# A change to a kernel

A Trainium2 kernel in Tile. Each change is traced through the code before it is run; then its result is given, and at the end why.

## The inputs

From the reference program:

~~~python
D_MODEL = 1024
BATCH = 1
SEQ = 1024
DEPTH = 1
S5_WIDTH = D_MODEL // 2
S5_GROUP = 16
S5_GROUPS = S5_WIDTH // S5_GROUP
S5_STATE = 64
ATTN_HEADS = 8
HEAD_DIM = 64
ATTN_WIDTH = ATTN_HEADS * HEAD_DIM
Q_BLOCK = 128
FFN_HIDDEN = int(math.ceil(8 * D_MODEL / 3 / 256)) * 256
N_ADA = 6
RMS_EPS = 1e-6
IN_SIZES = (S5_WIDTH, ATTN_WIDTH, ATTN_WIDTH, ATTN_WIDTH, D_MODEL, D_MODEL)
IN_SPLITS = tuple(int(s) for s in np.cumsum(IN_SIZES)[:-1])
IN_WIDTH = int(sum(IN_SIZES))
kernel_name = "hybrid_s5_stickbreaking_adaln_block"
_drawn_inputs = setup_inputs
def setup_inputs(seed: int = 0) -> dict:
    key = jax.random.key(seed)
    ks = jax.random.split(key, 26)
    f32 = jnp.float32
    D, L, G, P, GS = D_MODEL, DEPTH, S5_GROUPS, S5_STATE, S5_GROUP
    def nrm(k, shape, s):
        return jax.random.normal(k, shape, f32) * s
    return {
        "x": nrm(ks[0], (BATCH, SEQ, D), 1.0),
        "c": nrm(ks[1], (BATCH, D), 1.0),
        "w_ada": nrm(ks[2], (L, D, N_ADA * D), 0.1 * D ** -0.5),
        "b_ada": nrm(ks[3], (L, N_ADA * D), 0.1),
        "norm1_g": 1.0 + nrm(ks[4], (L, D), 0.01),
        "w_in": nrm(ks[5], (L, D, IN_WIDTH), D ** -0.5),
        "lam_re": -0.5 + nrm(ks[6], (L, G, P), 0.01),
        "lam_im": jnp.pi * jnp.arange(P, dtype=f32)[None, None, :] + nrm(ks[7], (L, G, P), 0.01),
        "log_dt": jax.random.uniform(ks[8], (L, G), f32, math.log(1e-3), math.log(1e-1)),
        "b_re": nrm(ks[9], (L, G, P, GS), (2.0 * GS) ** -0.5),
        "b_im": nrm(ks[10], (L, G, P, GS), (2.0 * GS) ** -0.5),
        "c_re": nrm(ks[11], (L, G, GS, P), (2.0 * P) ** -0.5),
        "c_im": nrm(ks[12], (L, G, GS, P), (2.0 * P) ** -0.5),
        "d_skip": nrm(ks[13], (L, G, GS), 1.0),
        "w_glu": nrm(ks[14], (L, S5_WIDTH, S5_WIDTH), S5_WIDTH ** -0.5),
        "b_glu": nrm(ks[15], (L, S5_WIDTH), 0.02),
        "w_a": nrm(ks[16], (L, S5_WIDTH, D), S5_WIDTH ** -0.5),
        "w_b": nrm(ks[17], (L, ATTN_WIDTH, D), ATTN_WIDTH ** -0.5),
        "w_o": nrm(ks[18], (L, D, D), D ** -0.5),
        "norm2_g": 1.0 + nrm(ks[19], (L, D), 0.01),
        "w_ffn_gate": nrm(ks[20], (L, D, FFN_HIDDEN), D ** -0.5),
        "w_ffn_up": nrm(ks[21], (L, D, FFN_HIDDEN), D ** -0.5),
        "w_ffn_down": nrm(ks[22], (L, FFN_HIDDEN, D), FFN_HIDDEN ** -0.5),
        "norm_f_g": 1.0 + nrm(ks[23], (D,), 0.01),
    }
def setup_inputs(seed=0):
    import zlib
    import numpy as np
    out = dict(_drawn_inputs(seed))
    spreads = {}
    factors = {'norm1_g': 8.0,
     'lam_re': 64.0,
     'lam_im': 64.0,
     'log_dt': 64.0,
     'b_re': 64.0,
     'b_im': 64.0,
     'c_re': 64.0,
     'c_im': 64.0,
     'd_skip': 2.8,
     'w_glu': 8.0,
     'b_glu': 64.0,
     'norm2_g': 32.291,
     'norm_f_g': 32.829}
    for name, (base, spread) in spreads.items():
        noise = np.random.default_rng([zlib.crc32(name.encode()), seed]).standard_normal(out[name].shape)
        drawn = base * np.exp(spread * noise) if base else spread * noise
        out[name] = __import__('jax').numpy.asarray(drawn.astype(out[name].dtype))
    for name, factor in factors.items():
        out[name] = (out[name] * factor).astype(out[name].dtype)
    return out
~~~

## The kernel

This version passes the check below. Parts that the changes do not touch are left out, as marked.

~~~python
import math
from contextlib import ExitStack
import concourse.bass as bass
import concourse.tile as tile
from concourse import mybir
from concourse._compat import with_exitstack
from concourse.masks import make_identity
F32 = mybir.dt.float32
F32R = mybir.dt.float32r
I32 = mybir.dt.int32
AF = mybir.ActivationFunctionType
ALU = mybir.AluOpType
PSUM = bass.MemoryType.PSUM
# ... lines 14 to 22 left out
class S5:
    def __init__(self, tc, pool, work, psum, ident, lam_reT, lam_imT, log_dtT, b_re, b_im, c_re, c_im, d_skip):
        self.tc, self.nc = tc, tc.nc
        self.pool, self.work, self.psum, self.ident = pool, work, psum, ident
# ... lines 27 to 64 left out
        return self.work.tile([128, 16], F32, name="tmp", bufs=24)
    def steps(self):
        pool, work, tmp = self.pool, self.work, self.tmp
        lre, lim, ldt = self.rows
        v = self.nc.vector
        tt, ts, stt = v.tensor_tensor, v.tensor_scalar, v.scalar_tensor_tensor
        dt, ar, th, n, r = (tmp() for _ in range(5))
        self.vexp(dt, ldt, tmp)
        tt(ar, lre, dt, ALU.mult)
# ... lines 74 to 79 stand in the diff
            for k in (TP1, TP2, TP3):
                stt(th, n, -k, th, ALU.mult, ALU.add)
        reduce(n, th)
        yield
        names = ("ang", "an", "aw", "sa", "ca")
        ang, an, w, s, c = (work.tile([128, 16, 8], F32, name=k, bufs=1) for k in names)
        v.tensor_copy(ang[:, :, 0], th)
        for k in range(7):
            ts(ang[:, :, k + 1], th, 8.0 * 2 ** k, None, ALU.mult)
        reduce(an, ang)
        ph = ang
        ts(ph, ang, 0.5, None, ALU.mult)
        tt(w, ph, ph, ALU.mult)
        yield
        ts(s, w, 1.0 / math.factorial(13), None, ALU.mult)
# ... lines 95 to 100 stand in the diff
        ts(c, c, 1.0, None, ALU.add)
        yield
        s2 = an
        self.wr = wr = pool.tile([128, 16, 8], F32, name="wr")
        self.wi = wi = pool.tile([128, 16, 8], F32, name="wi")
        tt(s2, s, s, ALU.mult)
        ts(wr, s2, -2.0, 1.0, ALU.mult, ALU.add)
        stt(wi, s, 2.0, c, ALU.mult, ALU.mult)
        s2, cn, sn = s2[:, :, 0], wr[:, :, 0], wi[:, :, 0]
        self.lpr = lpr = pool.tile([128, 16, 9], F32, name="lpr")
        self.lpi = lpi = pool.tile([128, 16, 9], F32, name="lpi")
        t1 = work.tile([128, 16, 9], F32, name="lpt1", bufs=1)
        t2 = work.tile([128, 16, 9], F32, name="lpt2", bufs=1)
        v.memset(lpr[:, :, 0:1], 1.0)
        v.memset(lpi[:, :, 0:1], 0.0)
        tt(lpr[:, :, 1], r, cn, ALU.mult)
        tt(lpi[:, :, 1], r, sn, ALU.mult)
        for a in (1, 2, 4):
            b = [128, 16, a]
            self.cmul(v, lpr[:, :, a + 1:2 * a + 1], lpi[:, :, a + 1:2 * a + 1],
                      lpr[:, :, 1:a + 1], lpi[:, :, 1:a + 1],
                      lpr[:, :, a:a + 1].broadcast_to(b), lpi[:, :, a:a + 1].broadcast_to(b),
# ... lines 123 to 127 left out
        yield
        nr, d, zr, zi, q = tmp(), tmp(), tmp(), tmp(), tmp()
        ni = lpi[:, :, 1]
        tt(q, r, s2, ALU.mult)
        stt(nr, q, -2.0, r, ALU.mult, ALU.add)
        ts(nr, nr, -1.0, None, ALU.add)
# ... lines 134 to 146 left out
        yield
    def load(self):
# ... lines 149 to 151 left out
        nc.sync.dma_start(out=self.br, in_=b_re.rearrange("o (r g) p i -> (o g p) r i", g=2))
        nc.sync.dma_start(out=self.bi, in_=b_im.rearrange("o (r g) p i -> (o g p) r i", g=2))
        self.cl = []
        for srcs in ((c_re, c_im), (c_im, c_re)):
            cl = work.tile([128, 4, 2, 64], F32, name="cl", bufs=2)
            for k, src in enumerate(srcs):
                nc.sync.dma_start(out=cl[:, :, k], in_=src.rearrange("o (t g) i p -> (o g i) t p", t=4))
            self.cl.append(cl)
        self.dsk = pool.tile([32, 16], F32, name="dsk")
# ... lines 161 to 168 stand in the diff
        self.bbi = bbi = pool.tile([128, 16, 16], F32, name="bbi")
        sh = [128, 16, 16]
        self.cmul(v, bbr, bbi, br, bi, zr.unsqueeze(2).broadcast_to(sh), zi.unsqueeze(2).broadcast_to(sh), t1, t2)
        self.bst = bst = pool.tile([128, 16, 2, 16], F32, name="bst")
        self.A = A = pool.tile([128, 16, 2, 9], F32, name="A")
        self.B = B = pool.tile([128, 16, 2, 9], F32, name="B")
# ... lines 175 to 186 stand in the diff
            ps = self.psum.tile([128, 512], F32, name="tp")
            for t in range(4):
                nc.tensor.transpose(ps[:, 128 * t:128 * t + 128], cl[:, t].rearrange("p a b -> p (a b)"), self.ident)
            nc.scalar.copy(dst.rearrange("p g i -> p (g i)"), ps)
        self.dT = pool.tile([16, 32], F32, name="dT")
        ps = self.psum.tile([128, 512], F32, name="tp")
        nc.tensor.transpose(ps[0:16, 0:32], self.dsk, self.ident[0:32, 0:32])
        nc.vector.tensor_copy(self.dT, ps[0:16, 0:32])
    def phases(self):
# ... lines 196 to 207 left out
    def inject(self, m):
        nc, work, v = self.nc, self.work, self.nc.vector
        r0 = slice(4 * m, 4 * m + 4)
        er, ei = (work.tile([128, 4, 8, 16], F32, name="e", bufs=2) for _ in range(2))
        p1, p2 = (work.tile([128, 4, 4, 16], F32, name=k, bufs=1) for k in ("p1", "p2"))
        nc.scalar.copy(er[:, :, 7], self.bbr[:, r0])
        nc.scalar.copy(ei[:, :, 7], self.bbi[:, r0])
        for n in (1, 2, 4):
            src, dst = slice(8 - n, 8), slice(8 - 2 * n, 8 - n)
            sh = [128, 4, n, 16]
            self.cmul(v, er[:, :, dst], ei[:, :, dst], er[:, :, src], ei[:, :, src],
                      self.lpr[:, r0, n:n + 1].unsqueeze(3).broadcast_to(sh),
                      self.lpi[:, r0, n:n + 1].unsqueeze(3).broadcast_to(sh),
                      p1[:, :, :n], p2[:, :, :n])
        inj = work.tile([128, 2, 4, 128], F32, name="inj")
        for k, e in ((0, er), (1, ei)):
            ps = self.psum.tile([128, 512], F32, name="s5a")
            for r in range(4):
                nc.tensor.transpose(ps[:, 128 * r:128 * r + 128], e[:, r].rearrange("p j i -> p (j i)"), self.ident)
            nc.scalar.copy(inj[:, k].rearrange("p r q -> p (r q)"), ps)
        self.inj = inj
    def outputs(self, m):
        nc, work = self.nc, self.work
        v, gp = nc.vector, nc.gpsimd
        g0 = slice(8 * m, 8 * m + 8)
        o = work.tile([128, 8, 9, 16], F32, name="o")
        A = self.A.rearrange("p r g e -> p (r g) e")
        B = self.B.rearrange("p r g e -> p (r g) e")
        for h in range(2):
# ... lines 237 to 242 left out
            v.tensor_tensor(ot, cs, B[:, gs].unsqueeze(3).broadcast_to(sh), ALU.mult)
            v.tensor_tensor(os, cb, A[:, gs].unsqueeze(3).broadcast_to(sh), ALU.mult)
            v.tensor_tensor(os, os, ot, ALU.add)
        rt = work.tile([16, 8, 128], F32, name="rt", bufs=1)
        bst = self.bst.rearrange("p r g i -> p (r g) i")
        for h in range(2):
            ps = self.psum.tile([128, 512], F32, name="s5a")
            for q in range(4):
                g = 4 * h + q
                nc.tensor.matmul(ps[0:16, 128 * q:128 * q + 128], lhsT=bst[:, 8 * m + g],
                                 rhs=o[:, g, 0:8].rearrange("p e i -> p (e i)"), start=True, stop=True)
            nc.scalar.copy(rt[:, 4 * h:4 * h + 4].rearrange("p g q -> p (g q)"), ps[0:16])
        dd = work.tile([16, 8, 16], F32, name="dd", bufs=1)
        sh = [16, 8, 16]
        v.tensor_tensor(dd, self.ident[0:16, 0:16].unsqueeze(1).broadcast_to(sh),
                        self.dT[:, g0].unsqueeze(2).broadcast_to(sh), ALU.mult)
        v.tensor_tensor(rt[:, :, 0:16], rt[:, :, 0:16], dd, ALU.add)
        tz = work.tile([128, 8, 128], F32, name="tz")
        gp.memset(tz, 0.0)
        for j in range(8):
            eng = nc.sync if j % 2 else nc.scalar
            eng.dma_start(out=tz[16 * j:16 * j + 16, :, 16 * j:128], in_=rt[:, :, 0:128 - 16 * j])
        self.o, self.tz = o, tz
    def run(self, m, u_src, y_dst, more):
# ... lines 267 to 309 left out
        for hf in range(2):
# ... lines 311 to 317 left out
            nc.scalar.copy(y[:, 4 * hf:4 * hf + 4].rearrange("p g c -> p (g c)"), p)
# ... lines 319 to 323 left out
P = 128
KT = 8
# ... lines 326 to 330 left out
GB = 2
# ... lines 332 to 353 left out
    def tile(self, shape, dtype, name=None):
        pool, tag, *bufs = self.pools[self.n % len(self.pools)]
        self.n += 1
        return pool.tile(shape, dtype, name=tag, bufs=bufs[0] if bufs else None)
class Again:
    def __init__(self, tiles):
        self.tiles, self.n = tiles, 0
    def tile(self):
        self.n += 1
        return self.tiles[self.n % len(self.tiles)]
# ... lines 364 to 366 left out
class Block:
    def __init__(self, tc, ins, out):
        self.tc, self.nc = tc, tc.nc
        self.i, self.out = ins, out
        self.turn = self.turn4 = 0
    def pool(self, name, bufs=1, space=None, side="left"):
# ... lines 373 to 375 left out
    def weight(self, src, scale=None, lo_eng=None, hi_eng=None, first=None, ring=None):
# ... lines 377 to 384 left out
        if scale is not None:
            sv = st.rearrange("p (a b) -> p a b", b=src.shape[-1]) if len(src.shape) == 3 else st
            nc.gpsimd.tensor_tensor(sv, sv, scale, ALU.mult)
        if hi_eng is None:
            nc.scalar.copy(h, st)
# ... lines 390 to 393 left out
    def next_ring(self):
        self.turn += 1
        return self.wring[(self.turn - 1) % len(self.wring)]
    def operand(self, a, b=None, op=None, tiles=None, add=None, lo=None, stage=None):
# ... lines 398 to 406 left out
        nc.scalar.copy(h, a)
        self.last_lo = (lo or nc.vector).tensor_tensor(l, a, h.bitcast(F32), ALU.subtract)
        return h, l
    def rstd(self, pool, ss, n):
        nc = self.nc
        v, y, a = (pool.tile([P, n], F32, name=x) for x in ("rv", "ry", "ra"))
        nc.vector.tensor_scalar(v, ss, 1.0 / 1024.0, 1e-6, ALU.mult, ALU.add)
        self.after(nc.scalar.activation(y, v, AF.Ln), self.fence)
        nc.scalar.activation(y, y, AF.Exp, scale=-0.5)
        nc.vector.tensor_tensor(a, y, y, ALU.mult)
        nc.vector.tensor_tensor(a, a, v, ALU.mult)
        nc.vector.tensor_scalar(a, a, -0.5, 1.5, ALU.mult, ALU.add)
        nc.vector.tensor_tensor(y, y, a, ALU.mult)
        return y
    def rstd_s(self, ss, y, h, b=None):
        act = self.nc.scalar.activation
        b, bh = b or (self.eps[:, 0:1], self.eps[:, 1:2])
        self.after(act(y, ss, AF.Ln, bias=b, scale=1.0 / 1024.0), self.fence)
        self.root = act(y, y, AF.Exp, scale=-0.5)
        act(h, ss, AF.Identity, bias=bh, scale=-0.5 / 1024.0)
        self.nc.scalar.mul(h, h, y)
        act(h, h, AF.Identity, bias=self.eps[:, 2:3], scale=y)
        self.nc.scalar.mul(y, y, h)
        return y
    def rstd_p(self, ss, y, h, b=None):
        act, ts = self.nc.scalar.activation, self.nc.gpsimd.tensor_scalar
        b, bh = b or (self.eps[:, 0:1], self.eps[:, 1:2])
        act(y, ss, AF.Ln, bias=b, scale=1.0 / 1024.0)
        act(y, y, AF.Exp, scale=-0.5)
        ts(h, ss, -0.5 / 1024.0, bh, ALU.mult, ALU.add)
        ts(h, h, y, y, ALU.mult, ALU.mult)
        ts(y, h, 1.5, y, ALU.add, ALU.mult)
# ... lines 439 to 447 left out
    def consts(self, const):
        nc, i = self.nc, self.i
        self.cond = const.tile([P, KT], F32, name="cond")
        nc.sync.dma_start(out=self.cond, in_=i["c"].rearrange("o (p k) -> (o p) k", k=KT))
        nc.scalar.activation(self.cond, self.cond, AF.Silu)
        self.exp_ln()
        self.ident = const.tile([P, P], F32, name="ident")
        make_identity(nc, self.ident)
        self.ones_r = const.tile([P, P], F32R, name="ones")
        nc.vector.tensor_scalar(self.ones_r, self.ident, 0.0, 1.0, ALU.mult, ALU.add)
        self.ones = self.ones_r.bitcast(F32)
    def rows(self, const):
        nc, i = self.nc, self.i
        self.rows_ = rows = const.tile([P, P], F32, name="rows")
        self.ld = ld = const.tile([16, 2], F32, name="ld")
# ... lines 463 to 468 left out
    def small(self, const, pp):
        nc, rows = self.nc, self.rows_
        nc.vector.tensor_copy(rows[0:16].rearrange("p (a b) -> p a b", a=2), self.ld.unsqueeze(2).broadcast_to([16, 2, 64]))
        self.cols = const.tile([P, P], F32, name="cols")
        ps = pp.tile([P, 512], F32, name="mm")
        nc.tensor.transpose(ps[:, 0:P], rows, self.ident)
        nc.vector.tensor_copy(self.cols, ps[:, 0:P])
    def start(self, const, up, s5p):
        nc, i = self.nc, self.i
        E = mybir.EngineType
        ss = const.tile([P, KT], F32, name="ss1")
        x_v = i["x"].rearrange("o (t p) d -> p (o t) d", p=P)
        w_v = i["w_ada"].rearrange("o (p k) n -> (o p) k n", k=KT)
        u_v = i["w_in"][0].rearrange("(k p) n -> p k n", p=P)
        self.hT = [[self.PA.tile([P, 2, 512], F32R, name="pa") for _ in range(KT)], []]
        with self.pool("s0", 1, side="right") as sp, self.pool("s0a", 1, side="right") as ap, self.pool("s5t", 1, side="right") as st, \
                self.pool("s0p", 1, PSUM) as pp, self.pool("s0t", 2, PSUM) as tp, self.pool("s0x", 1, PSUM) as xp, self.pool("s0m", 2, PSUM) as mp, \
                self.tc.manual_schedule(engines={E.PE, E.Activation, E.DVE, E.Pool, E.SP}):
            x = [None] * KT
            ps = pp.tile([P, 2, KT], F32, name="adap")
            mod = const.tile([P, 2, KT], F32, name="mod1")
            G = const.tile([P, KT], F32, name="G1")
            ws, us, ada, turned = [None] * 4, [None] * 4, {}, {}
            def load(h):
                for t in range(4 * h, 4 * h + 4):
                    x[t] = sp.tile([P, 1024], F32, name="x", bufs=KT)
                    nc.sync.dma_start(out=x[t], in_=x_v[:, t])
            def u_load(a):
                self.turn += 1
                ring = self.wring[a] if a < 3 else (ap, "u3h", "u3l", self.wring[0][3], "ws", 2)
                pool, ht, lt, spool, stag, sbufs = ring
                w = spool.tile([P, 1024], F32, name=stag, bufs=sbufs)
                nc.sync.dma_start(out=w.rearrange("p (k n) -> p k n", n=512), in_=u_v[:, 2 * a:2 * a + 2, 0:512])
                us[a] = w, pool.tile([P, 1024], F32R, name=ht), pool.tile([P, 1024], F32R, name=lt)
            def u_split(a):
                w, h, l = us[a]
                nc.scalar.copy(h, w)
                nc.vector.tensor_tensor(l, w, h.bitcast(F32), ALU.subtract)
                ws[a] = self.w3((h, l), 512)
            def ada_load(g):
                ada[g] = []
                for q in range(2):
                    for a in range(2):
                        w = self.PB.tile([P, 4, 256], F32, name="pb")
                        n = 1024 * q + 256 * g
                        self.last_ada = nc.sync.dma_start(out=w, in_=w_v[:, 4 * a:4 * a + 4, n:n + 256])
                        ada[g].append(w)
            def ada_products(g):
                t = xp.tile([P, 512], F32, name="mm")
                for q in range(2):
                    for k in range(KT):
                        self.ada_mm(t[:, 256 * q:256 * q + 256], k, ada[g][2 * q + k // 4][:, k % 4])
                ada[g] = ap.tile([P, 512], F32, name="acc", bufs=2)
                nc.scalar.copy(ada[g], t)
            def ada_sums(g):
                for q in range(2):
                    for j in range(2):
                        c = 256 * q + P * j
                        nc.tensor.matmul(ps[:, q, 2 * g + j:2 * g + j + 1], lhsT=ada[g][:, c:c + P], rhs=self.ones[:, 0:1], start=True, stop=True)
                s = slice(2 * g, 2 * g + 2)
# ... lines 529 to 559 stand in the diff
                    for m in ms:
                        for n, (a, b) in enumerate(((0, 0), (1, 0), (0, 1))):
                            nc.tensor.matmul(acc[m], lhsT=ws[k // 2][a][:, k % 2, P * m:P * m + P], rhs=self.hT[h][k][:, b], start=k + n == 0, stop=k + n == KT + 1)
            def store(h, m):
                u = up.tile([P, 8, 64], F32, name="us", bufs=4)
                self.upin = (nc.vector.tensor_copy if m % 2 else nc.scalar.copy)(u, acc[m].rearrange("p (c j) -> p j c", j=8))
# ... lines 566 to 590 stand in the diff
                modulate(0, k + 1)
# ... lines 592 to 622 stand in the diff
                    modulate(1, 1)
# ... lines 624 to 642 stand in the diff
        n = kts * 3
        j = 0
        for k in range(kts):
            for a, b in PRODUCTS:
                self.nc.tensor.matmul(ps, lhsT=w[a][:, k], rhs=act[h][k][:, b], start=(j == 0), stop=(j == n - 1))
                j += 1
    def w3(self, w, n=P):
        return [t.rearrange("p (k n) -> p k n", n=n) for t in w]
    def u_weight(self, a, ring=None):
        src = self.i["w_in"][0].rearrange("(k p) n -> p k n", p=P)[:, 2 * a:2 * a + 2, 0:512]
        return self.w3(self.weight(src, lo_eng=self.nc.gpsimd, ring=ring), 512)
    def v_proj(self, vp):
        nc = self.nc
        src = self.i["w_in"][0].rearrange("(k p) n -> p k n", p=P)
        for c in range(2):
            ws = [self.w3(self.weight(src[:, 4 * a:4 * a + 4, 1536 + 256 * c:1792 + 256 * c], first=self.last_ada), 256) for a in range(2)]
            for t in range(KT):
                ps = self.mm.tile([P, 512], F32, name="mm")
                j = 0
                for k in range(KT):
# ... lines 663 to 667 left out
                (nc.vector.tensor_copy if t % 2 else nc.scalar.copy)(v, ps[:, 0:256])
                nc.sync.dma_start(out=self.vD[P * t:P * t + P, 256 * c:256 * c + 256], in_=v)
    def gate(self, g, m, gp, first=None, ring=None, mm=None):
        nc = self.nc
        w = self.w3(self.weight(self.in_cols(2048 + 1024 * g + P * m), first=first, ring=ring, hi_eng=g and nc.gpsimd or None, lo_eng=g and nc.gpsimd or None))
        for h in range(2):
            ps = (mm or self.mm).tile([P, 512], F32, name="mm")
            self.project(ps, w, h, self.hT)
            st = gp.tile([P, 512], F32, name="gst")
            if h:
                nc.vector.tensor_copy(st, ps)
            else:
                nc.scalar.copy(st, ps)
            nc.sync.dma_start(out=self.gD[g, P * m:P * m + P, 512 * h:512 * h + 512], in_=st)
    def qk_proj(self, hp, qp, kp, first):
        nc = self.nc
        q, k = qp.tile([P, 1024], F32, name="q"), kp.tile([P, 1024], F32, name="k")
        for c0, t in ((512, q), (1024, k)):
            w = self.w3(self.weight(self.in_cols(c0 + P * hp), first=first, lo_eng=nc.gpsimd, ring=self.wring[0]))
            for h in range(2):
                ps = self.mm.tile([P, 512], F32, name="mm")
                self.project(ps, w, h, self.hT)
                s = slice(512 * h, 512 * h + 512)
                if t is q:
                    nc.scalar.activation(t[:, s], ps, AF.Copy, scale=0.125)
# ... lines 693 to 709 left out
    def fillers(self, qk, qp, kp, gp):
# ... lines 711 to 720 left out
        for j, (n, i) in enumerate(jobs):
# ... lines 722 to 726 left out
            for h in range(2):
                s = slice(512 * h, 512 * h + 512)
                ps = self.mm.tile([P, 512], F32, name="mm")
                c = 0
                for k in range(KT):
                    for a, b in PRODUCTS:
                        self.pinned(ps, lhsT=loaded[j][a][:, k], rhs=self.hT[h][k][:, b], start=c == 0, stop=c == 23)
                        c += 1
                        if c == 24:
                            if n == "q":
                                nc.scalar.activation(t[:, s], ps, AF.Copy, scale=0.125)
                            elif n == "k":
                                nc.vector.tensor_copy(t[:, s], ps)
                            else:
                                st = gp.tile([P, 512], F32, name="gst")
                                (nc.vector.tensor_copy if h else nc.scalar.copy)(st, ps)
                                nc.sync.dma_start(out=self.gD[1, P * i:P * i + P, s], in_=st)
                        yield
    def scores(self, u, qk, work):
# ... lines 746 to 764 left out
        else:
            nc.scalar.copy(a, z)
        nc.scalar.activation(st, a, AF.Abs)
        nc.scalar.activation(st, st, AF.Exp, scale=-1.0)
        nc.scalar.activation(st, st, AF.Ln, bias=1.0)
# ... lines 770 to 772 left out
    def sums(self, u, work):
# ... lines 774 to 776 left out
        r = self.accp.tile([P, 2, 512], F32, name="acc")
# ... lines 778 to 787 left out
        if kb:
            g.row = self.rows.tile()
            nc.scalar.copy(g.row[0:1, :, c], r[0:1, :, fs])
# ... lines 791 to 795 left out
    def values(self, u, out):
# ... lines 797 to 801 left out
        if kb == 0:
            self.nc.scalar.copy(out[:, 512 * u.Q:512 * u.Q + 512], g.av)
    def attention(self, qk, qp, kp, vp, op, gp, work):
# ... lines 805 to 807 left out
        for n in range(RWB):
            t = work.tile([P, 2, 512], F32R, name=f"row{n}")
            nc.vector.tensor_scalar(t.rearrange("p a (b c) -> p (a b) c", c=P), self.ident.unsqueeze(1).broadcast_to([P, 8, P]), 0.0, None, ALU.mult)
# ... lines 811 to 817 left out
        fill = self.fillers(qk, qp, kp, gp)
        def some(n):
            for _ in range(n):
                next(fill, None)
        V = None
        for i in range(-LOOK, len(units) + 1):
# ... lines 824 to 826 left out
            if i > 0:
                u = units[i - 1]
                if u.group.av is None:
                    if u.Q == 0:
                        V = vp.tile([P, KT, P], F32, name="V")
# ... lines 832 to 834 left out
                    u.group.av = self.avp.tile([P, 512], F32, name="mm")
# ... lines 836 to 844 left out
    def ada_rest(self, n, ap, first, bufs=ARB):
        nc, i = self.nc, self.i
        w_v = i["w_ada"].rearrange("o (p k) n -> (o p) k n", k=KT)
        acc = ap.tile([P, 512], F32, name="acc")
        for k in range(0, KT, AK):
            w = ap.tile([P, AK, 512], F32, name="aw", bufs=bufs)
            self.after(nc.sync.dma_start(out=w, in_=w_v[:, k:k + AK, 512 * n:512 * n + 512]), first)
            for j in range(AK):
                cj = self.cond[:, k + j:k + j + 1]
                if k + j == 0:
                    nc.vector.tensor_scalar(acc, w[:, j], cj, None, ALU.mult)
                else:
                    nc.vector.scalar_tensor_tensor(acc, w[:, j], cj, acc, ALU.mult, ALU.add)
        nc.sync.dma_start(out=self.aD[:, n - 4], in_=acc)
# ... lines 859 to 871 left out
    def ada_cols(self, const, tp, pp):
        nc = self.nc
        ps = pp.tile([P, 512], F32, name="pa")
        for a in range(2):
            t = tp.tile([P, 1024], F32, name="ac")
            nc.sync.dma_start(out=t.rearrange("p (a b) -> p a b", a=2), in_=self.aD[:, 2 + 2 * a:4 + 2 * a])
            for k in range(KT):
                nc.tensor.matmul(ps[:, 8 * a + k:8 * a + k + 1], lhsT=t[:, P * k:P * k + P], rhs=self.ones[:, 0:1], start=True, stop=True)
        self.mod2 = const.tile([P, 16], F32, name="mod2")
        self.G2 = const.tile([P, KT], F32, name="G2")
        nc.vector.tensor_tensor(self.mod2, ps[:, 0:16], self.cols[:, 88:104], ALU.add)
        nc.vector.scalar_tensor_tensor(self.G2, self.mod2[:, 8:16], 1.0, self.cols[:, 56:64], ALU.add, ALU.mult)
    def split(self, hi, lo, src, eng=None):
        self.nc.scalar.copy(hi, src)
        (eng or self.nc.vector).tensor_tensor(lo, src, hi.bitcast(F32), ALU.subtract)
    def glu(self, yp_, y2p, tp):
# ... lines 888 to 899 left out
        for c in range(2):
            w = self.w3(self.weight(src[:, :, 256 * c:256 * c + 256]), 256)
            for m in (2 * c, 2 * c + 1):
                wm = [t[:, :, P * (m % 2):P * (m % 2) + P] for t in w]
                for h in range(2):
                    s = slice(512 * h, 512 * h + 512)
                    ps = self.mm.tile([P, 512], F32, name="mm")
                    self.project(ps, wm, h, self.halves(yp), 4)
                    sg = tp.tile([P, 512], F32, name="sg", bufs=3)
                    self.sig = nc.scalar.activation(sg, ps, AF.Sigmoid, bias=self.cols[:, 112 + m:113 + m])
# ... lines 910 to 913 left out
    def branch_a(self, y2p, tp, ap):
        nc, i = self.nc, self.i
        src = i["w_a"][0].rearrange("(k p) n -> p k n", p=P)
        for c in range(4):
# ... lines 918 to 920 left out
            for m in (2 * c, 2 * c + 1):
                for h in range(2):
# ... lines 923 to 926 left out
                    ps = self.mm.tile([P, 512], F32, name="mm")
# ... lines 928 to 931 left out
    def branch_b(self, ops, const, tp, pa, spare, g1):
        nc, i = self.nc, self.i
        mg = [[pool.tile([P, 2, 512], F32R, name=n) for _ in range(KT)] for pool, n in ((self.PA, "pa"), (self.PB, "pb"))]
        src = i["w_b"][0].rearrange("(k p) n -> p k n", p=P)
        ws = [self.w3(self.weight(src[:, :, 0:256]), 256)]
        for c in range(4):
            if c == 1:
                self.ada_row(g1, 0, tp, pa, ("ac", "pa"))
            if c == 2:
                self.ada_cols(const, tp, pa)
# ... lines 942 to 965 left out
    def pieces(self, i, a, b, pool, tag, stage=None):
        out = []
        for j in range(2):
            flat = lambda t: t.rearrange("p a b -> p (a b)")
            tiles = tuple(pool.tile([P, 1024], F32R, name=tag) for _ in range(2))
            out.append(self.operand(flat(a[j]), b and flat(b[j]), SIGN_B[i], tiles, self.nc.vector, self.nc.vector, stage))
        return lambda p, k: out[k // 2][p][:, 512 * (k % 2):512 * (k % 2) + 512]
    def wo_product(self, ps, t, ks, mg, ws):
        for k in ks:
            for j, (a, b) in enumerate(PRODUCTS):
                self.nc.tensor.matmul(ps, lhsT=mg[t // 4][k][:, a, P * (t % 4):P * (t % 4) + P], rhs=ws[k // 2][b][:, k % 2],
                                      start=k + j == 0, stop=k + j == KT + 1)
    def attend_out(self, mg, g1, const, tp, pp, tpp):
        nc, i = self.nc, self.i
        mod, G = self.mod2, self.G2
        self.eps = const.tile([P, 19], F32, name="eps")
# ... lines 982 to 986 left out
        for c in range(2):
            cs = slice(512 * c, 512 * c + 512)
            gc = g1[:, cs].unsqueeze(1).broadcast_to([P, 2, 512])
            ws = [self.w3(self.weight(src[:, 2 * a:2 * a + 2, cs], scale=gc), 512) for a in range(4)]
            for t in range(KT if c == 0 else 0):
# ... lines 992 to 994 left out
            for t in range(KT):
                if c or t > 3:
                    ps[t] = pp.tile([P, 512], F32, name="wo")
                    self.wo_product(ps[t], t, range(KT), mg, ws)
                elif t == 0:
                    for tt in range(4):
                        ps[tt] = tpp.tile([P, 512], F32, name="tq")
                    for k in range(KT):
# ... lines 1003 to 1008 left out
                if t % 4 == 0:
                    f = [[self.F.tile([P, 2, 512], F32, name=f"f{y}") for _ in range(2)] for y in range(2)]
                xh = self.rp.tile([P, 1024], F32, name="row") if t % 4 == 3 else tp.tile([P, 1024], F32, name="xh")
                xhs.append(xh)
                ss = const.tile([P, 1], F32, name="ss2", bufs=2)
                nc.scalar.activation(xh, x1[t], AF.Square, accum_out=ss)
                r = self.rstd_s(ss, *(const.tile([P, 1], F32, name=n, bufs=2) for n in ("r2", "h2")))
                nc.scalar.mul(xh, x1[t], r)
                if t % 2 == 0:
                    continue
                for k in range(0, KT, 2):
                    q = tpp.tile([P, 512], F32, name="tq").rearrange("p (k t) -> p k t", k=2)
                    s = slice(P * (t % 4 - 1), P * (t % 4 - 1) + 256)
                    for kk in range(2):
                        for tt in range(2):
                            nc.tensor.transpose(q[:, kk, P * tt:P * tt + P], xhs[t - 1 + tt][:, P * (k + kk):P * (k + kk) + P], self.ident)
                        o = f[k // 4][k % 4 // 2][:, kk, s]
                        G_, m_ = G[:, k + kk:k + kk + 1], mod[:, k + kk:k + kk + 1]
                        if kk:
                            nc.vector.tensor_scalar(o, q[:, kk], G_, m_, ALU.mult, ALU.add)
                        else:
                            nc.scalar.activation(o, q[:, kk], AF.Identity, bias=m_, scale=G_)
                if t == 3:
                    b11, b21 = f
                    self.B = {2: self.pieces(2, b11, None, self.PA, "pa")}
# ... lines 1034 to 1036 left out
    def ffn(self, const, tp):
# ... lines 1038 to 1041 left out
        for j in range(10):
# ... lines 1043 to 1046 left out
            elif j % 2 and j < 2 * STEPS[0]:
                rows = [tp.tile([P, 1024], F32, name="ft") for _ in range(2)]
# ... lines 1049 to 1056 left out
        self.down(const, tp, g2)
    def plain(self, pair, wv):
# ... lines 1059 to 1068 left out
        parts = self.B[2], self.b21
        us = [self.X.tile([P, 1024], F32, name="x1") for _ in range(2)]
        for h in range(2):
            if h:
                parts = self.pieces(2, b12, None, self.PB, "pb"), self.pieces(5, b22, None, self.PB, "pb")
                self.B[5] = parts[1]
            for x in range(2):
                ps = [self.banks.tile([P, 512], F32) for _ in range(2)]
# ... lines 1077 to 1088 left out
    def gate_up(self, pair, wv, tp):
        nc = self.nc
        A = {}
        for x, y in ((1, 0), (1, 1), (0, 0), (0, 1)):
            t = A[x, y] = self.W.tile([P, 2, 4, P], F32, name="wb")
            for q in range(2):
                nc.sync.dma_start(out=t[:, q], in_=wv[q][:, 4 * y:4 * y + 4, 256 * pair + P * x:256 * pair + P * x + P])
        C = [[self.F.tile([P, 1024], F32, name="f1") for _ in range(2)] for _ in range(2)]
        M = [{}, {}]
        flat = lambda t: t.rearrange("p q k n -> p (q k n)")
        for n, i in enumerate(ORDER):
            if i not in self.B:
# ... lines 1101 to 1103 left out
                self.B[i] = self.pieces(i, u, v, pool, tag, Turns((tp, "ft")))
            a, b = TERMS_A[i]
            w = self.operand(flat(A[a]), b and flat(A[b]), SIGN_A[i], None, *(nc.vector if pair == 0 or (i, e) in AENG else nc.gpsimd for e in range(2)))
# ... lines 1107 to 1125 left out
    def seven(self, ps, w, q, i):
        j = 0
        for k in range(4):
            for x, y in PRODUCTS:
                self.nc.tensor.matmul(ps, lhsT=w[x][:, q, k], rhs=self.B[i](y, k), start=(j == 0), stop=(j == 11))
                j += 1
    def combine(self, i, m, c):
        tt = self.nc.vector.tensor_tensor
        if i == 2:
            self.nc.scalar.copy(c[3], m[2])
        elif i == 4:
            tt(c[2], m[4], c[3], ALU.add)
        elif i == 5:
            self.nc.scalar.copy(c[1], m[5])
# ... lines 1140 to 1173 left out
    def down(self, const, tp, g2):
# ... lines 1175 to 1179 left out
        self.turn = 0
        acc = {}
        for i in (4, 5, 7, 2, 3, 1, 6):
            pool, tag = (self.PB, "pb") if i in (4, 5, 7) else (self.X, "x1")
            acc[i] = [pool.tile([P, 2, 512], F32, name=tag) for _ in range(2)]
            if i in FROM:
                x, y = FROM[i]
                for a in range(2):
                    nc.sync.dma_start(out=acc[i][a], in_=self.cD[:, 2 * a:2 * a + 2] if i == 7 else
                                      x_v[:, 4 * x + 2 * a:4 * x + 2 * a + 2, 512 * y:512 * y + 512])
        def tiles():
            pool, ht, lt = ring[self.turn % len(ring)][0:3]
            self.turn += 1
# ... lines 1193 to 1202 left out
        def closing(n):
            for t in range(4):
                for o, a, op in CLOSE.get(n, ()):
                    o, a = (acc[z][t // 2][:, t % 2] for z in (o, a))
# ... lines 1207 to 1209 left out
        for s, np_ in enumerate(STEPS):
# ... lines 1211 to 1213 left out
            for n, i in enumerate(ORDER if s else FIRST):
# ... lines 1215 to 1232 left out
                for t in range(4):
# ... lines 1234 to 1239 left out
                    m = {z: acc[z][t // 2][:, t % 2] for z in acc}
                    if s == 0 and i not in FROM:
                        (nc.scalar.copy if (n * 4 + t) % 2 else nc.vector.tensor_copy)(m[i], ps)
# ... lines 1243 to 1249 left out
        def close(t, row, ss):
            if t == ROWS[-1]:
                r = self.rstd_p(ss[:, 1:2], small[:, t, 2:3], small[:, t, 3:4], (small[:, t, 4:5], small[:, t, 5:6]))
                nc.scalar.mul(row[:, L], row[:, L], r)
# ... lines 1254 to 1257 left out
            r = (self.rstd_p if t < 4 else self.rstd_s)(ss[:, 0:1], small[:, t, 2:3], small[:, t, 3:4])
            nc.vector.scalar_tensor_tensor(row, row, r, gf, ALU.mult, ALU.mult)
            nc.sync.dma_start(out=out[:, t], in_=row)
        small = const.tile([P, KT, 6], F32, name="ss3")
        last = None
        for t in ROWS:
            ss = small[:, t, 0:2]
            row = self.PA.tile([P, 1024], F32, name="pa")
            sq = tp.tile([P, 1024], F32, name="ft")
            for c in range(2):
# ... lines 1268 to 1274 left out
                nc.vector.tensor_tensor(row[:, cs], ps, acc[((7, 5), (2, 6))[t // 4][c]][t % 4 // 2][:, t % 2], ALU.add)
                if t == ROWS[-1]:
                    nc.scalar.activation(sq[:, cs], row[:, cs], AF.Square, accum_out=ss[:, c:c + 1])
                    if c == 0:
                        for n, f in ((4, 1.0), (5, -0.5)):
                            nc.gpsimd.tensor_scalar(small[:, t, n:n + 1], ss[:, 0:1], f / 1024.0, self.eps[:, n - 4:n - 3], ALU.mult, ALU.add)
# ... lines 1281 to 1283 left out
            if t != ROWS[-1]:
                nc.scalar.activation(sq, row, AF.Square, accum_out=ss[:, 0:1])
            last = (t, row, ss)
        close(*last)
    def run(self):
        tc, nc, i = self.tc, self.nc, self.i
        with ExitStack() as es:
# ... lines 1291 to 1297 left out
            self.cD = dram.tile([P, KT // 2, 512], F32, name="cD")
# ... lines 1299 to 1301 left out
            const = es.enter_context(self.pool("const"))
# ... lines 1303 to 1306 left out
            self.PA = es.enter_context(self.pool("pa", KT))
            self.PB = es.enter_context(self.pool("pb", KT))
            mm = es.enter_context(self.pool("mm", 1, PSUM))
            mg_ = es.enter_context(self.pool("mg", 1, PSUM))
            with ExitStack():
                self.mm = Turns((mm, "mm"), (mg_, "mm"))
                self.consts(const)
                gps = ExitStack()
                gp = gps.enter_context(self.pool("g", GB, side="right"))
                with self.pool("us", 1, side="right") as up, self.pool("s5", 1, side="right") as pool:
                    self.start(const, up, pool)
                    with self.pool("s5w", 1, side="right") as work, self.pool("vs", 2, side="right") as vp, \
                            self.pool("ar", 1, side="right") as ap, self.pool("s5p", 2, PSUM) as psum, \
                            self.pool("mx", 2, PSUM) as mx:
                        s5 = self.s5
# ... lines 1322 to 1412 left out
~~~

## The check

Each version is built for the chip and then run in the instruction-level simulator with its race detector on. The run must end, and the outputs must be finite and agree with the reference within bounds. A version can fail by a data race, a semaphore race, a deadlock, NaN or inf, wrong values, a read of memory that it has not written, or a refusal by the build. The simulator fills memory that was never written with NaN and refuses most reads of bytes that still belong to an earlier tile. Tile gives a tile its slot at its first write; tiles of one tag take their slots in the order in which the code first writes them, while other ready work may be reordered; a deadlock over slots is found when the kernel is built.

## Change 1, to the kernel above

~~~diff
--- before.py
+++ after.py
@@ -74,6 +74,7 @@
         tt(th, lim, dt, ALU.mult)
         yield
         self.vexp(r, ar, tmp)
+        yield
         def reduce(n, th):
             ts(n, th, 1.0 / (2 * math.pi), MAGIC, ALU.mult, ALU.add)
             ts(n, n, -MAGIC, None, ALU.add)
@@ -95,6 +96,7 @@
         for k in (11, 9, 7, 5, 3):
             stt(s, s, (-1) ** (k // 2) / math.factorial(k), w, ALU.add, ALU.mult)
         stt(s, s, 1.0, ph, ALU.add, ALU.mult)
+        yield
         ts(c, w, -1.0 / math.factorial(14), None, ALU.mult)
         for k in (12, 10, 8, 6, 4, 2):
             stt(c, c, (-1) ** (k // 2) / math.factorial(k), w, ALU.add, ALU.mult)
@@ -161,8 +163,7 @@
         nc.sync.dma_start(out=self.dsk, in_=d_skip.rearrange("o g i -> (o g) i"))
     def matrices(self):
         nc, pool, work = self.nc, self.pool, self.work
-        v = nc.vector
-        ts = v.tensor_scalar
+        v, gp = nc.vector, nc.gpsimd
         br, bi, zr, zi, lpr, lpi = self.br, self.bi, self.zr, self.zi, self.lpr, self.lpi
         t1, t2 = (work.tile([128, 16, 16], F32, name=k, bufs=1) for k in ("bt1", "bt2"))
         self.bbr = bbr = pool.tile([128, 16, 16], F32, name="bbr")
@@ -175,12 +176,14 @@
         for g in range(2):
             h = slice(64 * g, 64 * g + 64)
             lo, hi = slice(0, 64), slice(64, 128)
-            v.tensor_copy(bst[lo, :, g], bbr[h])
-            v.tensor_copy(bst[hi, :, g], bbi[h])
-            v.tensor_copy(A[lo, :, g], lpr[h])
-            ts(A[hi, :, g], lpr[h], -1.0, None, ALU.mult)
-            ts(B[lo, :, g], lpi[h], -1.0, None, ALU.mult)
-            ts(B[hi, :, g], lpi[h], -1.0, None, ALU.mult)
+            gp.tensor_copy(A[lo, :, g], lpr[h])
+            gp.tensor_scalar(A[hi, :, g], lpr[h], -1.0, None, ALU.mult)
+            gp.tensor_scalar(B[lo, :, g], lpi[h], -1.0, None, ALU.mult)
+            gp.tensor_scalar(B[hi, :, g], lpi[h], -1.0, None, ALU.mult)
+            gp.tensor_copy(bst[lo, :, g], bbr[h])
+            gp.tensor_copy(bst[hi, :, g], bbi[h])
+    def turned(self):
+        nc, pool = self.nc, self.pool
         self.C = pool.tile([128, 32, 16], F32, name="C")
         self.Cs = pool.tile([128, 32, 16], F32, name="Cs")
         for cl, dst in zip(self.cl, (self.C, self.Cs)):
@@ -529,31 +532,33 @@
                 b = self.cols[:, 64:80].rearrange("p (q k) -> p q k", q=2)
                 nc.vector.tensor_tensor(mod[:, :, s], ps[:, :, s], b[:, :, s], ALU.add)
                 nc.vector.scalar_tensor_tensor(G[:, s], mod[:, 1, s], 1.0, self.cols[:, 48 + 2 * g:50 + 2 * g], ALU.add, ALU.mult)
-            def squares(h):
-                for t in range(4 * h, 4 * h + 4):
-                    if t % 2:
-                        sq = ap.tile([P, 1024], F32, name="sqv")
-                        nc.vector.scalar_tensor_tensor(sq, x[t], 1.0, x[t], ALU.mult, ALU.mult, accum_out=ss[:, t:t + 1])
-                    else:
-                        sq = ap.tile([P, 1024], F32, name="sqa")
-                        nc.scalar.activation(sq, x[t], AF.Square, accum_out=ss[:, t:t + 1])
-            def scale(h):
-                r = self.rstd(const, ss[:, 4 * h:4 * h + 4], 4)
-                for t in range(4):
-                    xt, rt = x[4 * h + t], r[:, t:t + 1]
-                    if t == 0:
-                        nc.scalar.mul(xt, xt, rt)
-                    else:
-                        nc.vector.tensor_scalar(xt, xt, rt, None, ALU.mult)
+            def square(t, act):
+                sq = ap.tile([P, 1024], F32, name="sqa" if act else "sqv")
+                if act:
+                    nc.scalar.activation(sq, x[t], AF.Square, accum_out=ss[:, t:t + 1])
+                else:
+                    nc.vector.scalar_tensor_tensor(sq, x[t], 1.0, x[t], ALU.mult, ALU.mult, accum_out=ss[:, t:t + 1])
+            def scale(r, t):
+                if t % 4 == 0:
+                    nc.scalar.mul(x[t], x[t], r[:, t % 4:t % 4 + 1])
+                else:
+                    nc.vector.tensor_scalar(x[t], x[t], r[:, t % 4:t % 4 + 1], None, ALU.mult)
+            def idle(n):
+                for _ in range(n):
+                    nc.tensor.transpose(acc[3][:, 0:P], self.ident, self.ident)
             def turn(h, k):
                 q = turned[h, k] = tp.tile([P, 512], F32, name="tp")
                 for t in range(4):
                     nc.tensor.transpose(q[:, P * t:P * t + P], x[4 * h + t][:, P * k:P * k + P], self.ident)
             def modulate(h, k):
                 t, q = self.hT[h][k], turned[h, k]
-                nc.scalar.activation(t[:, 0], q, AF.Identity, bias=mod[:, 0, k:k + 1], scale=G[:, k:k + 1])
                 f = ap.tile([P, 512], F32, name="hf", bufs=2)
-                nc.vector.tensor_scalar(f, q, G[:, k:k + 1], mod[:, 0, k:k + 1], ALU.mult, ALU.add)
+                if h == 0 and k % 2 == 0:
+                    nc.scalar.activation(t[:, 0], q, AF.Identity, bias=mod[:, 0, k:k + 1], scale=G[:, k:k + 1])
+                    nc.vector.tensor_scalar(f, q, G[:, k:k + 1], mod[:, 0, k:k + 1], ALU.mult, ALU.add)
+                else:
+                    nc.scalar.activation(f, q, AF.Identity, bias=mod[:, 0, k:k + 1], scale=G[:, k:k + 1])
+                    nc.scalar.copy(t[:, 0], f)
                 nc.vector.tensor_tensor(t[:, 1], f, t[:, 0].bitcast(F32), ALU.subtract)
             def product(h, ks, ms):
                 for k in ks:
@@ -566,25 +571,30 @@
                 nc.sync.dma_start(out=self.uD[P * m:P * m + P, :, 64 * h:64 * h + 64], in_=u)
             self.rows(const)
             load(0)
+            ada_load(0)
             u_load(0)
-            ada_load(0)
+            ada_load(1)
             u_load(1)
-            ada_load(1)
             self.cond32 = ap.tile([P, KT, 32], F32, name="cond32")
             nc.vector.tensor_scalar(self.cond32, self.cond.unsqueeze(2).broadcast_to([P, KT, 32]), 1.0 / 32.0, None, ALU.mult)
-            squares(0)
-            scale(0)
+            acc = [(self.mm, mp)[m // 2].tile([P, 512], F32, name="mm") for m in range(4)]
+            idle(60)
+            for t in range(4):
+                square(t, t % 2 == 0)
+            r = self.rstd(const, ss[:, 0:4], 4)
+            for t in range(4):
+                scale(r, t)
             turn(0, 0)
             turn(0, 1)
-            u_split(0)
             self.small(const, xp)
             ada_products(0)
+            u_split(0)
             self.s5 = s5 = S5(self.tc, s5p, st, tp, self.ident, self.cols[:, 16:32], self.cols[:, 32:48], self.cols[:, 0:16],
                               *(i[n] for n in ("b_re", "b_im", "c_re", "c_im", "d_skip")))
             steps = s5.steps()
-            next(steps)
+            idle(5)
             ada_sums(0)
-            acc = [(self.mm, mp)[m // 2].tile([P, 512], F32, name="mm") for m in range(4)]
+            idle(14)
             for g in range(4):
                 k = 2 * g
                 modulate(0, k)
@@ -592,31 +602,40 @@
                 if g < 3:
                     u_split(g + 1)
                 if g == 0:
+                    ada_load(2)
                     u_load(2)
-                    ada_load(2)
-                    u_load(3)
                     load(1)
                 if g == 1:
                     ada_load(3)
-                if g == 2:
-                    squares(1)
-                    scale(1)
+                    u_load(3)
                 if g == 3:
                     break
+                if g == 2:
+                    square(4, True)
+                    square(5, False)
                 product(0, (k,), (0, 1))
                 ada_products(g + 1)
                 turn(0, k + 2)
                 product(0, (k,), (2, 3))
                 turn(0, k + 3)
-                next(steps)
+                if g < 2:
+                    next(steps)
+                if g == 1:
+                    next(steps)
+                if g == 2:
+                    square(6, True)
+                    square(7, True)
+                    r = self.rstd(const, ss[:, 4:8], 4)
+                    scale(r, 5)
                 ada_sums(g + 1)
                 product(0, (k + 1,), range(4))
+            for t in (4, 6, 7):
+                scale(r, t)
             s5.load()
             self.hT[1] = [self.PB.tile([P, 2, 512], F32R, name="pb") for _ in range(KT)]
             product(0, (6,), range(4))
             turn(1, 0)
             modulate(1, 0)
-            next(steps)
             for m in range(4):
                 if m == 2:
                     turn(1, 1)
@@ -624,19 +643,19 @@
                 product(0, (7,), (m,))
                 store(0, m)
             acc = [xp.tile([P, 512], F32, name="mm")] + [(self.mm, self.mm, mp)[m].tile([P, 512], F32, name="mm") for m in range(3)]
-            for k in range(4):
+            for k in range(6):
                 turn(1, k + 2)
                 product(1, (k,), range(4))
                 modulate(1, k + 2)
-                if k == 0:
+                if k < 5:
                     next(steps)
-            for k in (6, 7):
-                turn(1, k)
-                modulate(1, k)
-            s5.matrices()
+                else:
+                    s5.matrices()
             for m in range(4):
-                product(1, range(4, KT), (m,))
+                product(1, (6, 7), (m,))
                 store(1, m)
+                if m == 1:
+                    s5.turned()
     def in_cols(self, c0):
         return self.i["w_in"][0].rearrange("(k p) n -> p k n", p=P)[:, :, c0:c0 + P]
     def project(self, ps, w, h, act, kts=KT):
~~~

### Trace

1. Hunks in order.
- Hunks 1 and 2 add a `yield` after `self.vexp(r, ar, tmp)` and another after the last `stt` on `s`.
- Hunk 3 drops the name `ts` in `matrices`.
- Hunk 4 moves the six shifted copies into `bst`, `A` and `B` from `nc.vector` to `nc.gpsimd`. It also cuts the function at `def turned(self)`.
- Hunk 5 replaces `squares` and the old `scale` with `square(t, act)` and `scale(r, t)`. It adds `idle(n)`, which transposes into `acc[3][:, 0:P]`, and changes which engine writes `f` and which instruction writes `t[:, 0]` in `modulate`.
- Hunk 6 reorders the DMAs, allocates `acc` earlier and calls `idle`.
- Hunk 7 moves `ada_load(2)`, `u_load(3)`, the squares and scales of rows 4 to 7, and the `next(steps)` calls.
- Hunk 8 makes the second-half loop six trips long, moves `matrices` to trip 5, and places `turned` after store 1.

2. Generator count. Would `next(steps)` raise StopIteration, or leave the tail unrun? The printed yields before the change are: after `tt(th, lim, dt...)`, after `reduce(n, th)`, after `tt(w, ph, ph...)`, after `ts(c, c, 1.0...)`, before `nr, d, zr...`, and the last. That is 6. The old calls number 1 before the loop, 3 inside it (g = 0, 1, 2), 1 after `modulate(1, 0)` and 1 at k == 0, which is also 6, so a hidden yield is unlikely. Now there are 8 yields. Calls: g=0 gives one, g=1 gives two, g=2 gives none, and k = 0..4 gives five, for a total of 8. The eighth call runs everything up to the final yield, so `self.zr` and `self.zi` exist before `s5.matrices()` at k=5.

3. Names in the split function. `matrices` no longer has `ts`; its remaining lines use `gp.tensor_scalar`, `self.cmul(v, ...)` and `work.tile`. `turned` uses `nc`, `pool`, `self.psum`, `self.ident`, `self.cl` and `self.dsk`, all bound. In `start`, the local dictionary `turned` does not collide with the attribute `s5.turned`.

4. Pool operands. `gp.tensor_copy(A[lo, :, g], lpr[h])` takes [64, 16, 9] in fp32. For g=1 it reads partitions 64..127 and writes 0..63; `A[hi]` with g=0 goes the other way. All operands are in SBUF, so the rule against PSUM on GpSimd is not touched. Is the partition shift legal there? The Trainium skill (GPSIMD Engine Reference) warns only that a Pool instruction reading partitions another core wrote in the preceding Pool instruction needs a semaphore wait. The sources `lpr`, `lpi`, `bbr` and `bbi` are written through `v` in the lines printed; none of the six instructions reads another's output. The six outputs are disjoint by half and by g. Later readers in `outputs` are on Vector and TensorE, and Tile orders them by tile. No page gives a rule on shifted starts, so a small doubt stays.

5. `idle` and PSUM. `acc` is built before `idle(60)`. `acc[3]` comes from `mp` (2 slots) and is first written by `idle`, so it holds a slot before `acc[2]` does. Both slots are free, so neither waits. Banks: s0p 1, s0t 2, s0x 1, s0m 2, mm 1, mg 1, giving 8 as before. Does the identity leak into the sum? The first product on `acc[3]` has k=0, n=0, so `start=k + n == 0` is true and overwrites all 512 columns. `idle(5)` and `idle(14)` both precede the g loop, so nothing lands inside the open group. All writers are TensorE in program order, and the transposes share dtype F32 with `ident`.

6. Second use of `mp`. The new `acc[3]` after the `store(0, m)` calls takes a slot freed by `acc[2]` or `acc[3]`. Both stores stand earlier in code, so the wait is backward.

7. SP order against slots. `pb` has 8 slots: `ada_load(0)` and `ada_load(1)` fill them. `ada_load(2)` at g=0 waits for `ada_products(0)`, which stands before the loop. `ada_load(3)` at g=1 waits for `ada_products(1)`, issued in trip g=0. With two staging slots `ws`, `u_load(2)` waits at most for `u_split(0)`, now after `ada_products(0)` but still before the loop; `u_load(3)` at g=1 waits at most for `u_split(1)`, from g=0. `u_split(3)` runs at g=2, after its load. The full ring list is left out. `load(1)` comes at g=0, ahead of `square(4, True)` at g=2. The eight `pb` tiles of `hT[1]` need `ada_products(3)`, which is in trip g=2. There is no forward wait.

8. Squares and scales. First half: `square` covers t = 0..3, `rstd` takes `ss[:, 0:4]`, and `scale` covers t = 0..3. Second half at g=2: squares 4, 5, then 6, 7, so all of `ss[:, 4:8]` is written before `rstd`. The single-slot `ry` tile is reused there, and its old readers `scale(r, 0..3)` stand long before. `scale(r, 5)` reads column 1; after the loop 4, 6 and 7 read columns 0, 2 and 3. Each row is scaled once, before `turn(1, 0)`.

9. `modulate`. On the even path of h=0 the old form remains. Otherwise ACT writes `f`, ACT copies it to the F32R half, and Vector subtracts. `f` is complete fp32, so hi plus lo still represents it. With `hf` at 2 slots, every reader of an old `f` precedes the new write.
For g=0, `ada_sums(0)` is before the loop; for g=3, `ada_sums(3)` is in trip 2. So `mod` and `G` are ready.

10. Second-half loop. k=0 turns 2, multiplies k=0 and modulates 2; k=3 turns 5; k=5 turns 7, multiplies 5 and modulates 7. Then `product(1, (6, 7), (m,))` closes with `stop` at 7+2 = 9. Each k is used exactly once, after its modulate. `tp` has 2 slots: `turn(1, 2)` reuses that of `turned[1, 0]`, modulated earlier. `turned()` takes three `tp` tiles, each freed by its own copy.

11. Does `turned` come early enough? It runs at m == 1 inside the same pools; `cl` and `dsk` were loaded by `s5.load()`. `C`, `Cs` and `dT` are read only in later phases.

12. Weighing. Every moved read has its writer ahead in program order, yields match calls, and no slot waits on later work. The riskiest new accesses are the partition-shifted Pool copies, which rest on Vector-written sources plus Tile's waits, and the `idle` writes into `acc[3]`, closed by `start=k + n == 0`. The forecast is a pass, with the residual doubt mostly on Pool operand rules and the left-out ring lines.

Verdict before the run: it passes the check (chance of passing: 88 in 100).

### Result

The version passed the check.

## Why change 1 passed

A near version deadlocked:

~~~text
DeadlockException: Deadlock detected!
Tile tp_306 (needed by I-307, InstMatmult from kernel.py::549) is waiting for a slot of tag 'tp' (without tag= or offset=, a tile's tag is its name) of pool 's0t' (bufs=2); all of that tag's slots are held by tp_270, tp_275.
Tile pb_464 (needed by I-465, InstDMACopy from kernel.py::517) is waiting for a slot of tag 'pb' (without tag= or offset=, a tile's tag is its name) of pool 'pb' (bufs=8); all of that tag's slots are held by pb_173, pb_175, pb_177, pb_179, pb_347, pb_349, pb_351, pb_353.
If the tiles on a line above must be live at the same time, raise bufs= for their tag or give some of them another tag.
[cut]
~~~

From that version to this one:

~~~diff
--- before.py
+++ after.py
@@ -545,7 +545,6 @@
                     nc.vector.tensor_scalar(x[t], x[t], r[:, t % 4:t % 4 + 1], None, ALU.mult)
             def idle(n):
-                q = tp.tile([P, 512], F32, name="tp")
                 for _ in range(n):
-                    nc.tensor.transpose(q[:, 0:P], self.ident, self.ident)
+                    nc.tensor.transpose(acc[3][:, 0:P], self.ident, self.ident)
             def turn(h, k):
                 q = turned[h, k] = tp.tile([P, 512], F32, name="tp")
@@ -579,4 +578,5 @@
             self.cond32 = ap.tile([P, KT, 32], F32, name="cond32")
             nc.vector.tensor_scalar(self.cond32, self.cond.unsqueeze(2).broadcast_to([P, KT, 32]), 1.0 / 32.0, None, ALU.mult)
+            acc = [(self.mm, mp)[m // 2].tile([P, 512], F32, name="mm") for m in range(4)]
             idle(60)
             for t in range(4):
@@ -596,5 +596,4 @@
             ada_sums(0)
             idle(14)
-            acc = [(self.mm, mp)[m // 2].tile([P, 512], F32, name="mm") for m in range(4)]
             for g in range(4):
                 k = 2 * g
~~~

The weak point is the two-slot tag `tp` of `s0t`. `turn(0, 0)` and `turn(0, 1)` take both slots, and their readers `modulate(0, k)` and `modulate(0, k + 1)` need `mod` and `G`, which need the matmuls of `ada_sums(0)`.

In the near version every `idle` call took a `tp` tile. The message shows `tp_306`, needed by the transpose in `idle`, waiting on `tp_270` and `tp_275`, likely `turned[0, 0]` and `turned[0, 1]`. The call is likely `idle(5)`. It stands before `ada_sums(0)` on TensorE, and E.PE is under `manual_schedule`, so the sums stay behind it: a cycle. The `pb_464` line is likely a consequence: `ada_load(3)` waits for tiles held for `ada_products(1)`, behind the same transpose.

The passing line is `nc.tensor.transpose(acc[3][:, 0:P], self.ident, self.ident)`, with `acc` now built before `idle(60)`. `acc[3]` comes from `mp`, whose two slots are free there, and repeated writes ask for no further slot. The first product on it has `start=k + n == 0` true, so the identity data is overwritten.

The deciding rule, from the message and the code, is that a first write waiting for a slot must not precede, on its in-order engine, the work that frees it.

The trace in hindsight. Step 5 decided it: `acc[3]` comes from `mp`, both slots are free, and both later `idle` calls precede the g loop. Step 7 correctly finds `ada_products(1)` ahead of `ada_load(3)`. The trace never set `idle` against the full `tp` tag, though its `acc[3]` argument holds.

Recounted: 8 yields and 8 `next(steps)` calls, 8 PSUM banks, 3 `tp` tiles in `turned`.

The result settles the builder's acceptance of the partition-shifted Pool copies doubted in step 4, not their behaviour on a chip (not run). Step 7 leaned on the left-out `wring` entries, and step 11's "read only in later phases" on left-out readers.

To carry over. When filler matmuls are added on an in-order TensorE stream, check that their output tile needs no slot whose present holders are released only by work depending on later matmuls of that stream, and that the first real product into a reused accumulator has `start` true.
